# A change to a kernel

A Trainium2 kernel in Tile for eight cores. Each change is traced through the code before it is run; then its result is given, and at the end why.

## The inputs

From the reference program:

~~~python
D_MODEL = 1024
BATCH = 1
SEQ = 128
DEPTH = 1
DEC_BATCH = 1
DEC_SEQ = 1024
PAST_LEN = 256
GRID_W = 64
CONV_CH = D_MODEL
CONV_W = 31
CONV_PAD = CONV_W // 2
RET_HEADS = 4
RET_DK = 256
RET_DV = 512
RET_QK_W = RET_HEADS * RET_DK
RET_V_W = RET_HEADS * RET_DV
CHUNK = 128
MLP_W = 4 * D_MODEL
PROJ_W = 2 * CONV_CH + 2 * RET_QK_W + 2 * RET_V_W + 2 * D_MODEL
ROPE_BASE = 10000.0
EPS = 1e-6
kernel_name = "hybrid_conformer_retention_dit_step"
_drawn_inputs = setup_float32
def setup_float32(seed: int = 0) -> dict:
    key = jax.random.key(0)
    ks = jax.random.split(key, 24)
    f32 = jnp.float32
    def nrm(k, shape, scale):
        return jax.random.normal(k, shape, f32) * scale
    base_logit = jnp.log(2.0 ** (5.0 + jnp.arange(RET_HEADS, dtype=f32)) - 1.0)
    return {
        "x_prompt": nrm(ks[0], (BATCH, SEQ, D_MODEL), 1.0),
        "x_sample": nrm(ks[1], (DEC_BATCH, DEC_SEQ, D_MODEL), 1.0),
        "c": nrm(ks[2], (DEC_BATCH, D_MODEL), 1.0),
        "state_ret": nrm(ks[3], (DEC_BATCH, DEPTH, 2, RET_HEADS, RET_DK, RET_DV), 0.05),
        "c_ctx": nrm(ks[4], (D_MODEL,), 1.0),
        "norm1_g": 1.0 + nrm(ks[5], (DEPTH, D_MODEL), 0.02),
        "norm2_g": 1.0 + nrm(ks[6], (DEPTH, D_MODEL), 0.02),
        "w_mod": nrm(ks[7], (DEPTH, D_MODEL, 6 * D_MODEL), D_MODEL ** -0.5),
        "b_mod": nrm(ks[8], (DEPTH, 6 * D_MODEL), 0.02),
        "w_in": nrm(ks[9], (DEPTH, D_MODEL, PROJ_W), D_MODEL ** -0.5),
        "conv_dw": nrm(ks[10], (DEPTH, CONV_W, CONV_CH), CONV_W ** -0.5),
        "conv_b": nrm(ks[11], (DEPTH, CONV_CH), 0.02),
        "conv_norm_g": 1.0 + nrm(ks[12], (DEPTH, CONV_CH), 0.02),
        "w_conv_out": nrm(ks[13], (DEPTH, CONV_CH, D_MODEL), CONV_CH ** -0.5),
        "ret_decay_logit": base_logit[None, None, :] + nrm(ks[14], (DEPTH, 2, RET_HEADS), 0.1),
        "w_ret_out": nrm(ks[15], (DEPTH, RET_V_W, D_MODEL), RET_V_W ** -0.5),
        "w_out": nrm(ks[16], (DEPTH, D_MODEL, D_MODEL), D_MODEL ** -0.5),
        "w_mlp1": nrm(ks[17], (DEPTH, D_MODEL, MLP_W), D_MODEL ** -0.5),
        "w_mlp2": nrm(ks[18], (DEPTH, MLP_W, D_MODEL), MLP_W ** -0.5),
        "final_norm_g": 1.0 + nrm(ks[19], (D_MODEL,), 0.02),
    }
def setup_float32(seed=0):
    import zlib
    import numpy as np
    out = dict(_drawn_inputs(seed))
    spreads = {}
    factors = {'state_ret': 200.0,
     'norm1_g': 4.45,
     'norm2_g': 9.152,
     'conv_b': 8.0,
     'conv_norm_g': 69.12,
     'final_norm_g': 19.579}
    for name, (base, spread) in spreads.items():
        noise = np.random.default_rng([zlib.crc32(name.encode()), seed]).standard_normal(out[name].shape)
        drawn = base * np.exp(spread * noise) if base else spread * noise
        out[name] = __import__('jax').numpy.asarray(drawn.astype(out[name].dtype))
    for name, factor in factors.items():
        out[name] = (out[name] * factor).astype(out[name].dtype)
    return out
def setup_inputs():
    return {k: jnp.asarray(v).astype(jnp.bfloat16) for k, v in setup_float32(0).items()}
~~~

## The kernel

This version passes the check below. Parts that the changes do not touch are left out, as marked.

~~~python
import ml_dtypes
import numpy as np
from concourse import mybir, bass
# ... lines 4 to 9 stand in the diff
        "c_ctx": (ALLAX,),
        "w_mod": (None, ALLAX, None),
        "conv_dw": (None, None, ALLAX),
        "conv_b": (None, ALLAX),
        "ret_decay_logit": (None, None, H2),
        "state_ret": (None, None, None, H2, None, "hbm"),
    }
def _tables():
    t = np.arange(1024)
    row = (t // 64).astype(np.float32)
    col = (t % 64).astype(np.float32)
    inv = 10000.0 ** (-np.arange(64, dtype=np.float32) / 64)
    ang = np.concatenate([row[None, :] * inv[:, None], col[None, :] * inv[:, None]], axis=0)
    cs = np.concatenate([np.cos(ang), np.sin(ang)], axis=1).astype(np.float32)
# ... lines 24 to 26 left out
    idx = np.concatenate([
        np.maximum(d, 0), np.maximum(-d, 0), (d >= 0) * 1.0, (d <= 0) * 1.0,
        np.broadcast_to(i + 1, (128, 128)), np.broadcast_to(128 - i, (128, 128)),
        127 - j, j, np.full((128, 1), 128.0), np.zeros((128, 1)),
        np.eye(128),
    ], axis=1).astype(np.float32)
    return cs.astype(ml_dtypes.bfloat16), idx.astype(ml_dtypes.bfloat16)
def kernel(tc, ins, outs):
    nc = tc.nc
    bf = mybir.dt.bfloat16
    f32 = mybir.dt.float32
    A = mybir.ActivationFunctionType
    ALU = mybir.AluOpType
    AX = mybir.AxisListType
    PE_TAPS = [14] + [t for t in range(31) if t % 2 == 0 and t != 14]
    DVE_TAPS = [15] + [t for t in range(31) if t % 2 == 1 and t != 15]
    T = 1152
    EPS = 1e-6
    cs_np, idx_np = _tables()
    cs_d = nc.inline_tensor(cs_np, name="ropetab")
    idx_d = nc.inline_tensor(idx_np, name="idxtab")
    state_d = nc.dram_tensor("state_recv", [8, 128, 1024], bf)
    pid = nc.sync.partition_id()
    w_in = ins["w_in"][0].rearrange("(k p) n -> p k n", p=128)
    def act(out, in_, func, **kw):
        return nc.scalar.activation(out, in_, func, **kw)
    from contextlib import ExitStack
# ... lines 54 to 79 stand in the diff
            return ps.tile(shape, dt, name="mm", tag="mm")
        magr = al("magr", [128, 8, 32], f32, 0, 0)
        mbgr = al("mbgr", [128, 8, 64], f32, 0, 8)
        a_r = al("a_r", [128, 8, 144], bf, 0, 8)
        y_r = al("y_r", [128, 8, 288], bf, 0, 8)
        rg_r = al("rg_r", [128, 8, 288], bf, 0, 8)
        bg_r = al("bg_r", [128, 8, 288], bf, 0, 10)
        ccg = (tc.collective(
            replica_groups=G,
            shared_outs=[magr[:], mbgr[:], a_r[:], y_r[:], rg_r[:], bg_r[:], state_d[:, :, :]],
            sems=7))
        cc = ccg.__enter__()
        def gather(i, out, src, pat="R p f -> S p R f", **kw):
            inc = cc.remote_dma_broadcast_einops(out, src, remote_sem=cc.sems[i], repeat=pat, **kw)
            cc.wait_inc(cc.sems[i], inc, acquire=[out])
        def a2a(i, out, src):
# ... lines 96 to 103 stand in the diff
        def load_x(t):
            xt = al(f"xt{t}", [128, 1024], bf, 0, 0)
            src = ins["x_sample"][0, t * 128:(t + 1) * 128, :] if t < 8 else ins["x_prompt"][0]
            nc.sync.dma_start(out=xt[:], in_=src)
            xts.append(xt)
        for t in range(4):
            load_x(t)
        identb = al("identb", [128, 128], bf, 0, 14)
        nc.scalar.dma_start(out=identb[:], in_=idx_d[:, 772:900])
        vec = al("vec", [112, 128], bf, 0, 0)
        for lo, hi, ap in ((0, 48, ins["b_mod"][0]), (48, 56, ins["norm1_g"][0]), (56, 64, ins["norm2_g"][0]),
                           (64, 72, ins["conv_norm_g"][0]), (72, 80, ins["final_norm_g"])):
            nc.gpsimd.dma_start(out=vec[lo:hi, :], in_=ap.rearrange("(a b) -> a b", b=128))
        nc.gpsimd.dma_start(out=vec[80:81, :], in_=ins["conv_b"][:, :])
        nc.gpsimd.dma_start(out=vec[81:112, :], in_=ins["conv_dw"][0])
        idx = al("idx", [128, 772], bf, 0, 1)
        dl = al("dl", [128, 2], bf, 0, 1)
        nc.scalar.preload_act_table_set("natural_log_exp_and_others")
        ones = al("ones", [128, 128], bf, 0, 14)
        nc.gpsimd.memset(ones[:], 1.0)
        epst = al("epst", [128, 1], f32, 0, 14)
        nc.gpsimd.memset(epst[:], EPS)
# ... lines 126 to 132 stand in the diff
        msch.__enter__()
        ce = al("ce", [128, 2], f32, 0, 0)
        act(ce[:], cT[:], A.Exp, scale=-1.0)
        nc.vector.tensor_scalar(ce[:], ce[:], 1.0, None, ALU.add)
        nc.vector.reciprocal(ce[:], ce[:])
        csil = al("csil", [128, 2], bf, 0, 2)
        nc.vector.tensor_tensor(csil[:], ce[:], cT[:], ALU.mult)
        def modpart(lo, hi, gi, recv, nm):
            n = hi - lo
            p = psum([128, 512])
            for k in range(n):
                nc.tensor.matmul(p[:, 2 * k:2 * k + 2], lhsT=wmod[:, (lo + k) * 128:(lo + k + 1) * 128], rhs=csil[:], start=True, stop=True)
# ... lines 145 to 148 left out
        ss = al("ss", [128, 9], f32, 0, 0)
        rr = al("rr", [128, 9], f32, 0, 0)
        jks = [al(f"junk{q}", [128, 1024], bf, 0, 0) for q in range(4)]
        dgr = al("dgr", [128, 9, 128], bf, 0, 0)
        xhT = al("xhT", [128, 8, T], bf, 0, 7)
        def sq_act(t):
            act(jks[t % 4][:], xts[t][:], A.Square, accum_out=ss[:, t:t + 1])
        def sq_dve(t):
            nc.vector.scalar_tensor_tensor(jks[t % 4][:], xts[t][:], 1.0, xts[t][:], ALU.mult, ALU.mult, accum_out=ss[:, t:t + 1])
        def rstd1(g0, g1):
            act(rr[:, g0:g1], ss[:, g0:g1], A.Ln, scale=1.0 / 1024, bias=epst[:])
            act(rr[:, g0:g1], rr[:, g0:g1], A.Exp, scale=-0.5)
        def mkdiag(g0, g1):
            for t in range(g0, g1):
                nc.vector.tensor_scalar(dgr[:, t], identb[:], rr[:, t:t + 1], None, ALU.mult)
        mA_own = modpart(0, 16, 0, magr, "mA")
        nc.vector.tensor_copy(wA[0:1, 0:1], mA_own[0:1, 0:1])
        nc.sync.dma_start(out=wAv[:, :, 0:128], in_=w_in[:, :, bass.ds(pid * 128, 128)])
# ... lines 167 to 231 stand in the diff
        nc.sync.dma_start(out=wAv[:, :, 256:512], in_=w_in[:, :, bass.ds(pid * 256 + 4096, 256)])
        nc.sync.dma_start(out=wBv[:, :, 0:256], in_=w_in[:, :, bass.ds(h * 256 + 2048, 256)])
        s0 = []
        for dr in range(2):
            st = al(f"s0_{dr}", [128, 2, 256], bf, 0, 6)
            nc.sync.dma_start(out=st[:], in_=ins["state_ret"][0, 0, dr, 0].rearrange("(t p) e -> p t e", p=128))
            s0.append(st)
        wC = wtile(0, 7)
        wCv = wC[:].rearrange("p (k n) -> p k n", k=8)
        nc.sync.dma_start(out=wCv[:, :, 0:256], in_=w_in[:, :, bass.ds(pid * 256 + 6144, 256)])
        nc.sync.dma_start(out=wCv[:, :, 256:512], in_=w_in[:, :, bass.ds(pid * 256 + 8192, 256)])
        xo = al("xo", [128, 1024], bf, 0, 5)
        xop = al("xop", [16, 1024], bf, 0, 5)
        nc.sync.dma_start(out=xo[:], in_=ins["x_sample"][0, bass.ds(pid * 128, 128), :])
        nc.sync.dma_start(out=xop[:], in_=ins["x_prompt"][0, bass.ds(pid * 16, 16), :])
        def load_cols(w, kt, ncol, c0, a, b):
            wt = wtile(a, b)
            wv = wt[:].rearrange("p (k n) -> p k n", k=kt)
            nc.sync.dma_start(out=wv, in_=w.rearrange("(k p) n -> p k n", p=128)[:, :, c0:c0 + ncol])
            return wv
        def load_w2(cs, a):
            r = []
            for c in cs:
                wt = wtile(a, 13)
                wv = wt[:].rearrange("p (k n) -> p k n", k=4)
                nc.sync.dma_start(out=wv, in_=ins["w_mlp2"][0].rearrange("(k p) n -> p k n", p=128)[:, c * 4:(c + 1) * 4, :])
                r.append(wv)
# ... lines 259 to 264 stand in the diff
            p = psum([128, 512])
            for k in range(8):
                nc.tensor.matmul(p[:, 0:n], lhsT=wv[:, k, c0:c0 + 128], rhs=xhT[:, k, t0:t0 + n], start=(k == 0), stop=(k == 7))
            cb(p[:, 0:n], t0, n)
# ... lines 269 to 329 stand in the diff
        PT = al("PT", [128, 9, 128], bf, 4, 6)
        y_s = al("y_s", [128, 8, 2, 144], bf, 6, 7)
        sout = al("sout", [128, 2, 2, 256], bf, 3, 6)
        v = al("v", [128, 9, 256], bf, 3, 6)
        order = [8, 0, 7, 1, 6, 2, 5, 3, 4]
        for t in order:
            p = psum([128, 512])
            for k in range(8):
                nc.tensor.matmul(p[:, 0:256], lhsT=xhT[:, k, t * 128:(t + 1) * 128], rhs=wAv[:, k, 256:512], start=(k == 0), stop=(k == 7))
            act(v[:, t], p[:, 0:256], A.Copy)
        def ktrans(n):
            p = psum([128, 1024], bf)
            for d in range(2):
                nc.tensor.transpose(p[:, d * 128:(d + 1) * 128], kT[:, d, n * 128:(n + 1) * 128], identb[:])
            nc.vector.tensor_scalar(kx[0][:, n], p[:, 0:256], kdec[:, 0:1], None, ALU.mult)
            act(kx[1][:, n], p[:, 0:256], A.Copy, scale=kdec[:, 1:2])
        def supd(dr, n):
            p = psum([128, 2, 256])
            for d in range(2):
                nc.tensor.matmul(p[:, d], lhsT=kx[dr][:, n, d * 128:(d + 1) * 128], rhs=v[:, n], start=True, stop=True)
# ... lines 350 to 353 left out
        Sb[0][0] = s0[0]
        Sb[1][7] = s0[1]
        prev = [s0[0], s0[1]]
        for st in range(7):
            for dr in range(2):
                n = st if dr == 0 else 7 - st
                p = supd(dr, n)
                nx = Sx[dr][st % 2]
                nc.vector.scalar_tensor_tensor(nx[:], prev[dr][:], sdec[:, dr:dr + 1], p[:], ALU.mult, ALU.add)
                nb = al(f"Sb{dr}_{st}", [128, 2, 256], bf, 3, 6)
# ... lines 364 to 370 stand in the diff
            for d in range(2):
                eng = nc.gpsimd if dr == 0 else nc.vector
                eng.tensor_tensor(
                    qx[:, d].rearrange("p (n i) -> p n i", i=128), qT[:, d, 0:1024].rearrange("p (n i) -> p n i", i=128),
                    qdec[dr][:].unsqueeze(1).broadcast_to([128, 8, 128]), ALU.mult)
# ... lines 376 to 382 stand in the diff
            pv_ = p[:, 0:n].rearrange("p (r w) -> p r w", w=w)
            av = aT[:, t0:t0 + n].rearrange("p (r w) -> p r w", w=w)
            for q, t in enumerate(PE_TAPS):
                s = t - 15
# ... lines 387 to 392 stand in the diff
            for t in DVE_TAPS:
                s = t - 15
                lo, hi = max(0, -s), w - max(0, s)
                if s == 0:
                    nc.vector.tensor_scalar(acc[:, t0:t0 + n], aT[:, t0:t0 + n], dwh[:, t:t + 1], cbv, ALU.mult, ALU.add)
                else:
                    nc.vector.scalar_tensor_tensor(accv[:, :, lo:hi], av[:, :, lo + s:hi + s], dwh[:, t:t + 1], accv[:, :, lo:hi], ALU.mult, ALU.add)
        for (t0, n, w), p in zip(SEG, pconv):
            pp = p[:, 0:n]
            if n == 512:
                nc.vector.tensor_tensor(a_s[:, t0 // 128:t0 // 128 + 4, 0:128], acc[:, t0:t0 + n].rearrange("p (s i) -> p s i", i=128), pp.rearrange("p (s i) -> p s i", i=128), ALU.add)
# ... lines 404 to 424 stand in the diff
                mms = [(v[:, n, e * 128:(e + 1) * 128], PT[:, n])]
                if n < 8:
                    for dr in range(2):
                        for d in range(2):
                            mms.append((Sb[dr][n][:, d, e * 128:(e + 1) * 128], qd_T[dr][:, d, n * 128:(n + 1) * 128]))
                for q, (l, r) in enumerate(mms):
                    nc.tensor.matmul(p[:, e, 0:128], lhsT=l, rhs=r, start=(q == 0), stop=(q == len(mms) - 1))
            if n < 8:
                act(y_s[:, n, :, 0:128], p[:, :, 0:128], A.Copy)
            else:
                for e in range(2):
                    act(y_s[:, :, e, 128:144], p[:, e, 0:128].rearrange("p (s i) -> p s i", i=16), A.Copy)
        for dr in range(2):
            p = supd(dr, 8)
            act(sout[:, dr], p[:], A.Copy)
        a2a(3, y_r[:], y_s[:].rearrange("p s e t -> p s (e t)"))
        w1 = [load_cols(ins["w_mlp1"][0], 8, 512, c * 512, 7, 12) for c in range(0, 5)]
        rg_s = al("rg_s", [128, 8, 2, 144], bf, 7, 7)
        bg_s = al("bg_s", [128, 8, 2, 144], bf, 7, 7)
        sqa = al("sqa", [128, 8, NT], bf, 7, 8)
        ra = al("ra", [128, NT], bf, 7, 8)
        an = al("an", [128, 8, NT], bf, 7, 8)
        sqy = al("sqy", [128, 16, NT], bf, 7, 8)
        mu = al("mu", [128, 4, NT], f32, 7, 8)
        mub = al("mub", [128, 4, NT], bf, 7, 8)
        rs = al("rs", [128, 4, NT], f32, 7, 8)
        rsb = al("rsb", [128, 4, NT], bf, 7, 8)
        an2 = al("an2", [128, 8, NT], bf, 7, 9)
        yb = al("yb", [128, 16, NT], bf, 7, 10)
        gather(6, state_d[:, :, :], sout[:].rearrange("p a b c -> p (a b c)"), "R p f -> S R p f")
        def gates(dst, c0, fn, scl, gi, recv):
            for e in range(2):
                def cb(p, t0, n, e=e, dst=dst, fn=fn, scl=scl):
                    if t0 < 1024:
                        act(dst[:, t0 // 128:t0 // 128 + 4, e, 0:128], p.rearrange("p (s i) -> p s i", i=128), fn, scale=scl)
                    else:
                        act(dst[:, :, e, 128:144], p.rearrange("p (s i) -> p s i", i=16), fn, scale=scl)
                proj(wCv, c0 + e * 128, cb)
            a2a(gi, recv[:], dst[:].rearrange("p s e t -> p s (e t)"))
        def rstd(dst, src, scale, tmp):
            act(tmp, src, A.Ln, scale=scale, bias=epst[:])
            act(dst, tmp, A.Exp, scale=-0.5)
        yv = y_r[:].rearrange("p r (e t) -> p (r e) t", t=NT)
        def statmm():
            nc.vector.tensor_tensor(sqa[:], a_r[:], a_r[:], ALU.mult)
            nc.vector.tensor_tensor(sqy[:], yv, yv, ALU.mult)
            p = psum([128, 512])
            for k in range(8):
                nc.tensor.matmul(p[:, 0:NT], lhsT=ones[:], rhs=sqa[:, k], start=(k == 0), stop=(k == 7))
            raf = tmpp.tile([128, NT], f32, name="raf", bufs=1)
            rstd(ra[:], p[:, 0:NT], 1.0 / 1024, raf[:])
            for hp in range(2):
                pm = psum([128, 2, 256])
                pq = psum([128, 2, 256])
                for q in range(2):
                    hh = hp * 2 + q
                    for k in range(4):
                        nc.tensor.matmul(pm[:, q, 0:NT], lhsT=ones[:], rhs=yv[:, hh * 4 + k], start=(k == 0), stop=(k == 3))
                    for k in range(4):
                        nc.tensor.matmul(pq[:, q, 0:NT], lhsT=ones[:], rhs=sqy[:, hh * 4 + k], start=(k == 0), stop=(k == 3))
                m_ = mu[:, hp * 2:hp * 2 + 2]
                r_ = rs[:, hp * 2:hp * 2 + 2]
                nc.vector.tensor_scalar(m_, pm[:, :, 0:NT], 1.0 / 512, None, ALU.mult)
                nc.vector.tensor_copy(mub[:, hp * 2:hp * 2 + 2], m_)
                nc.vector.tensor_tensor(r_, m_, m_, ALU.mult)
                nc.vector.scalar_tensor_tensor(r_, pq[:, :, 0:NT], 1.0 / 512, r_, ALU.mult, ALU.subtract)
                nc.vector.tensor_scalar(r_, r_, 0.0, None, ALU.max)
            rstd(rsb[:], rs[:], 1.0, rs[:])
        gates(rg_s, 0, A.Silu, 1.0, 4, rg_r)
        statmm()
        gates(bg_s, 256, A.Tanh, 0.5, 5, bg_r)
        nc.vector.tensor_tensor(an[:], a_r[:], ra[:].unsqueeze(1).broadcast_to([128, 8, NT]), ALU.mult)
        for k in range(8):
            act(an2[:, k], an[:, k], A.Silu, scale=gcn[:, k:k + 1])
        bshape = [128, 4, 4, NT]
        y4 = yv.rearrange("p (h k) t -> p h k t", h=4)
        yn = sqy
        yn4 = yn[:].rearrange("p (h k) t -> p h k t", h=4)
        nc.vector.tensor_tensor(yn4, y4, mub[:].unsqueeze(2).broadcast_to(bshape), ALU.subtract)
        nc.vector.tensor_tensor(yn4, yn4, rsb[:].unsqueeze(2).broadcast_to(bshape), ALU.mult)
        nc.vector.tensor_tensor(yb[:], yn[:], rg_r[:].rearrange("p r (e t) -> p (r e) t", t=NT), ALU.mult)
        mbf = al("mbf", [128, 64], f32, 7, 14)
        nc.vector.tensor_reduce(mbf[:], mbgr[:].rearrange("p r f -> p f r"), axis=AX.X, op=ALU.add)
        mB = mbf[:].rearrange("p (n c) -> p n c", c=2)
        mB2 = al("mB2", [128, 32, 2], f32, 7, 14)
        nc.vector.tensor_tensor(mB2[:], mB, vT[:, 16:48].unsqueeze(2).broadcast_to([128, 32, 2]), ALU.add)
        A2 = al("A2", [128, 8, 2], f32, 7, 14)
        nc.vector.scalar_tensor_tensor(A2[:], mB2[:, 16:24], 1.0, bc2(g2n), ALU.add, ALU.mult)
        G1h = al("G1h", [128, 8, 2], f32, 7, 14)
        nc.vector.tensor_scalar(G1h[:], mB2[:, 0:8], 0.5, None, ALU.mult)
        B2 = mB2[:, 8:16]
        G2 = mB2[:, 24:32]
        SP = ((0, 0, 128), (1, 128, 144))
        w1 += [load_cols(ins["w_mlp1"][0], 8, 512, c * 512, 8, 12) for c in range(5, 8)]
        bgv = bg_r[:].rearrange("p r (e t) -> p (r e) t", t=NT)
        zA = al("zA", [128, 8, NT], f32, 9, 10)
        for n in range(8):
            p = psum([128, 512])
            for k in range(8):
                nc.tensor.matmul(p[:, 0:NT], lhsT=wco[n // 4][:, k, (n % 4) * 128:(n % 4 + 1) * 128], rhs=an2[:, k], start=(k == 0), stop=(k == 7))
            nc.vector.scalar_tensor_tensor(zA[:, n], bgv[:, n], 1.0, p[:, 0:NT], ALU.add, ALU.mult)
        z = al("z", [128, 8, NT], bf, 10, 11)
        for n in range(8):
            p = psum([128, 512])
            for k in range(16):
                nc.tensor.matmul(p[:, 0:NT], lhsT=wro[n // 2][:, k, (n % 2) * 128:(n % 2 + 1) * 128], rhs=yb[:, k], start=(k == 0), stop=(k == 15))
            zt = tmpp.tile([128, NT], f32, name="zt", bufs=2)
            nc.vector.scalar_tensor_tensor(zt[:], bgv[:, 8 + n], 1.0, p[:, 0:NT], ALU.add, ALU.mult)
            nc.vector.tensor_tensor(z[:, n], zt[:], zA[:, n], ALU.add)
        w2 = load_w2(range(0, 8), 11)
        x2 = al("x2", [128, 8, NT], f32, 11, 13)
        sq2 = al("sq2", [128, 8, NT], bf, 11, 11)
        for n in range(8):
            p = psum([128, 512])
            for k in range(8):
                nc.tensor.matmul(p[:, 0:NT], lhsT=wo[n // 4][:, k, (n % 4) * 128:(n % 4 + 1) * 128], rhs=z[:, k], start=(k == 0), stop=(k == 7))
            for c, a, b in SP:
                nc.vector.scalar_tensor_tensor(x2[:, n, a:b], p[:, a:b], G1h[:, n, c:c + 1], xT[:, n, a:b], ALU.mult, ALU.add)
            act(sq2[:, n], x2[:, n], A.Square)
        p = psum([128, 512])
        for k in range(8):
            nc.tensor.matmul(p[:, 0:NT], lhsT=ones[:], rhs=sq2[:, k], start=(k == 0), stop=(k == 7))
        r2 = al("r2", [128, NT], f32, 11, 11)
        rstd(r2[:], p[:, 0:NT], 1.0 / 1024, r2[:])
        h2 = al("h2", [128, 8, NT], bf, 11, 12)
        for k in range(8):
            ht = tmpp.tile([128, NT], f32, name="ht", bufs=2)
            nc.vector.tensor_tensor(ht[:], x2[:, k], r2[:], ALU.mult)
            for c, a, b in SP:
                if c == 0:
                    act(h2[:, k, a:b], ht[:, a:b], A.Identity, scale=A2[:, k, c:c + 1], bias=B2[:, k, c:c + 1])
                else:
                    nc.vector.tensor_scalar(h2[:, k, a:b], ht[:, a:b], A2[:, k, c:c + 1], B2[:, k, c:c + 1], ALU.mult, ALU.add)
        hid = al("hid", [128, 32, NT], bf, 12, 13)
        for n in range(32):
            p = psum([128, 512])
            for k in range(8):
                nc.tensor.matmul(p[:, 0:NT], lhsT=w1[n // 4][:, k, (n % 4) * 128:(n % 4 + 1) * 128], rhs=h2[:, k], start=(k == 0), stop=(k == 7))
            rl = tmpp.tile([128, NT], bf, name="rl", bufs=3)
            act(rl[:], p[:, 0:NT], A.Relu)
            nc.vector.tensor_tensor(hid[:, n], rl[:], rl[:], ALU.mult)
        xg = al("xg", [128, 8, NT], bf, 13, 14)
        sq3 = al("sq3", [128, 8, NT], bf, 13, 14)
        pt = psum([128, 1024], bf)
        ptp = psum([128, 1024], bf)
        pr = psum([128, 512])
        for n in range(8):
            p = psum([128, 512])
            for k in range(32):
                nc.tensor.matmul(p[:, 0:NT], lhsT=w2[k // 4][:, k % 4, n * 128:(n + 1) * 128], rhs=hid[:, k], start=(k == 0), stop=(k == 31))
            x3 = tmpp.tile([128, NT], f32, name="x3", bufs=2)
            for c, a, b in SP:
                nc.vector.scalar_tensor_tensor(x3[:, a:b], p[:, a:b], G2[:, n, c:c + 1], x2[:, n, a:b], ALU.mult, ALU.add)
            act(sq3[:, n], x3[:], A.Square)
            nc.vector.tensor_scalar(xg[:, n], x3[:], gfn[:, n:n + 1], None, ALU.mult)
        for n in range(8):
            nc.tensor.matmul(pr[:, 0:1], lhsT=sq3[:, n, 0:128], rhs=ones[:, 0:1], start=(n == 0), stop=(n == 7))
        for n in range(8):
            nc.tensor.matmul(pr[0:16, 1:2], lhsT=sq3[:, n, 128:144], rhs=ones[:, 0:1], start=(n == 0), stop=(n == 7))
        for n in range(8):
            nc.tensor.transpose(pt[:, n * 128:(n + 1) * 128], xg[:, n, 0:128], identb[:])
            nc.tensor.transpose(ptp[0:16, n * 128:(n + 1) * 128], xg[:, n, 128:144], identb[:])
        r3 = al("r3", [128, 2], f32, 14, 14)
        rstd(r3[:, 0:1], pr[:, 0:1], 1.0 / 1024, r3[:, 0:1])
        act(r3[0:16, 1:2], pr[0:16, 1:2], A.Ln, scale=1.0 / 1024, bias=epst[0:16])
        act(r3[0:16, 1:2], r3[0:16, 1:2], A.Exp, scale=-0.5)
        fo = al("fo", [128, 1024], bf, 14, 14)
        fop = al("fop", [16, 1024], bf, 14, 14)
        nc.vector.tensor_scalar(fo[:, 0:512], pt[:, 0:512], r3[:, 0:1], None, ALU.mult)
        act(fo[:, 512:1024], pt[:, 512:1024], A.Copy, scale=r3[:, 0:1])
        nc.vector.tensor_scalar(fop[:], ptp[0:16, :], r3[0:16, 1:2], None, ALU.mult)
        so = outs[2]
        for R in range(8):
            hh, half = R // 2, R % 2
            for dr in range(2):
                nc.sync.dma_start(
                    out=so[0, 0, dr, hh, :, half * 256:(half + 1) * 256].rearrange("(t p) e -> p t e", p=128),
                    in_=state_d[R, :, dr * 512:(dr + 1) * 512].rearrange("p (t e) -> p t e", t=2))
        ccg.__exit__(None, None, None)
        fr = al("fr", [128, 8, 1024], bf, 14, 14)
        frp = al("frp", [128, 1024], bf, 14, 14)
        cc = es.enter_context(tc.collective(replica_groups=G, shared_outs=[fr[:], frp[:]], sems=2))
        gather(0, fr[:], fo[:])
        gather(1, frp[:], fop[:], "R p f -> S (R p) f")
        for R in range(8):
            nc.sync.dma_start(out=outs[1][0, R * 128:(R + 1) * 128, :], in_=fr[:, R])
        nc.sync.dma_start(out=outs[0][0], in_=frp[:])
~~~

## The check

Each version is built for the chip and then run in the instruction-level simulator with its race detector on. The run must end, and the outputs must be finite and agree with the reference within bounds. A version can fail by a data race, a semaphore race, a deadlock, NaN or inf, wrong values, a read of memory that it has not written, or a refusal by the build. The simulator fills memory that was never written with NaN and refuses most reads of bytes that still belong to an earlier tile. Tile gives a tile its slot at its first write; tiles of one tag take their slots in the order in which the code first writes them, while other ready work may be reordered; a deadlock over slots is found when the kernel is built.

## Change 1, to the kernel above

~~~diff
--- before.py
+++ after.py
@@ -4,6 +4,28 @@
 G = [list(range(8))]
 H2 = ("core_a", "core_b")
 ALLAX = ("core_a", "core_b", "hbm")
+OFF = {
+    'vT': 0, 'identb': 448, 'ones': 704, 'epst': 960, 'bg_r': 992, 'w6': 5600, 'w7': 13792, 'w8': 21984,
+    'w9': 30176, 'w4': 38368, 'w5': 46560, 'y_r': 54752, 'rg_r': 59360, 'a_r': 63968, 'mbgr': 66272, 'mB': 68320,
+    'mA': 68576, 'xhT': 68704, 'w3': 87136, 'mbf': 95328, 'mB2': 95584, 'A2': 95840, 'G1h': 95904, 'w10': 95968,
+    'w11': 104160, 'qT': 112352, 'kT': 116960, 'aT': 121568, 'xT': 123872, 's0_0': 126176, 's0_1': 127200, 'M': 95328,
+    'qd0': 128224, 'qd1': 128480, 'kdec': 95840, 'sdec': 95872, 'w12': 112352, 'w13': 126176, 'w14': 134368, 'w15': 142560,
+    'w16': 150752, 'acc': 128736, 'diag': 133344, 'xo': 137440, 'xop': 139488, 'dwh': 141536, 'w2': 95904, 'w17': 68704,
+    'w18': 76896, 'w19': 85088, 'kx0': 141664, 'kx1': 146272, 'cst': 104096, 'w1': 150880, 'v': 159072, 'yb': 158944,
+    'S0_0': 163680, 'S0_1': 165728, 'S1_0': 167776, 'S1_1': 169824, 'sout': 171872, 'Sb0_0': 173920, 'Sb1_0': 174944, 'Sb0_1': 175968,
+    'Sb1_1': 176992, 'Sb0_2': 178016, 'Sb1_2': 179040, 'Sb0_3': 180064, 'Sb1_3': 181088, 'Sb0_4': 182112, 'Sb1_4': 183136, 'Sb0_5': 184160,
+    'Sb1_5': 185184, 'Sb0_6': 186208, 'Sb1_6': 187232, 'wmod': 159072, 'w20': 992, 'w21': 9184, 'w22': 17376, 'w23': 25568,
+    'w24': 33760, 'w25': 41952, 'w26': 50144, 'w27': 58336, 'x2': 158944, 'rawk': 108192, 'qx0': 150880, 'qx1': 154976,
+    'PT': 188256, 'a_s': 190560, 'an2': 120544, 'csil': 112288, 'hid': 95968, 'y_s': 192864, 'sqy': 163552, 'zA': 54752,
+    'gt': 123872, 'sqa': 168160, 'an': 170464, 'mu': 172768, 'rs': 175072, 'z': 120544, 'h2': 163552, 'xg': 66528,
+    'sq3': 68832, 'idx': 141664, 'mub': 177376, 'rsb': 178528, 'mt0': 143232, 'mt1': 143744, 'ra': 122848, 'dl': 112320,
+    'lg': 144256, 'tmp2': 144288, 'dlf': 144320, 'fr': 992, 'rg_s': 179680, 'bg_s': 184288, 'rawq': 108192, 'dgr': 5600,
+    'sq2': 165856, 'xt0': 7904, 'xt1': 9952, 'xt2': 12000, 'xt3': 14048, 'junk0': 16096, 'junk1': 18144, 'junk2': 20192,
+    'junk3': 22240, 'xt4': 24288, 'xt5': 26336, 'xt6': 28384, 'xt7': 30432, 'xt8': 32480, 'ttk0': 123872, 'ttk1': 171360,
+    'ttk2': 173408, 'ttk3': 175456, 'ttq0': 123872, 'ttq1': 190560, 'ttq2': 192608, 'ttq3': 194656, 'fo': 17376, 'fop': 19424,
+    'frp': 21472, 'magr': 34528, 'r2': 66528, 'vec': 35552, 'magf': 35808, 'ss': 35936, 'rr': 36000, 'A1': 36064,
+    'B1': 36128, 'cT': 36192, 'ce': 36224, 'r3': 23520,
+}
 def input_shard_spec():
     return {
         "c": (None, ALLAX),
@@ -54,26 +76,12 @@
     with ExitStack() as es:
         arena = es.enter_context(tc.sbuf_pool(name="arena", bufs=1))
         tmpp = es.enter_context(tc.sbuf_pool(name="tmpp", bufs=2))
-        placed = []
-        LIM = 201 * 1024
-        def al(name, shape, dt, s0, s1, top=False):
+        def al(name, shape, dt, s0, s1):
             n = 4 if dt == f32 else 2
             for d in shape[1:]:
                 n *= d
             n = (n + 31) // 32 * 32
-            live = sorted((o, m) for (o, m, a, b) in placed if a <= s1 and s0 <= b)
-            if top:
-                off = LIM - n
-                for (o, m) in reversed(live):
-                    if o < off + n and off < o + m:
-                        off = o - n
-            else:
-                off = 0
-                for (o, m) in live:
-                    if o < off + n and off < o + m:
-                        off = o + m
-            assert 0 <= off <= LIM - n, (name, off, n)
-            placed.append((off, n, s0, s1))
+            off = OFF[name]
             return arena.tile(shape, dt, name=name, offset=off)
         ps = es.enter_context(tc.psum_pool(name="ps", bufs=8))
         def psum(shape, dt=f32):
@@ -96,8 +104,8 @@
             inc = cc.remote_dma_broadcast_einops(out, src, remote_sem=cc.sems[i], rearrange="R P S F -> S P R F")
             cc.wait_inc(cc.sems[i], inc, acquire=[out])
         cT = al("cT", [128, 2], bf, 0, 0)
-        nc.sync.dma_start(out=cT[:, 0:1], in_=ins["c"][0].rearrange("(p o) -> p o", o=1))
-        nc.sync.dma_start(out=cT[:, 1:2], in_=ins["c_ctx"].rearrange("(p o) -> p o", o=1))
+        nc.scalar.dma_start(out=cT[:, 0:1], in_=ins["c"][0].rearrange("(p o) -> p o", o=1))
+        nc.scalar.dma_start(out=cT[:, 1:2], in_=ins["c_ctx"].rearrange("(p o) -> p o", o=1))
         wmod = al("wmod", [128, 6144], bf, 0, 2)
         nc.sync.dma_start(out=wmod[:, 0:2048], in_=ins["w_mod"][0, :, 0:2048])
         xts = []
@@ -126,7 +134,7 @@
         wn = [0]
         def wtile(a, b):
             wn[0] += 1
-            return al(f"w{wn[0]}", [128, 4096], bf, a, b, top=True)
+            return al(f"w{wn[0]}", [128, 4096], bf, a, b)
         wA = wtile(0, 3)
         wAv = wA[:].rearrange("p (k n) -> p k n", k=8)
         msch = tc.manual_schedule(engines={mybir.EngineType.PE, mybir.EngineType.DVE, mybir.EngineType.Activation})
@@ -167,65 +175,12 @@
         nc.sync.dma_start(out=wAv[:, :, 128:256], in_=w_in[:, :, bass.ds(pid * 128 + 1024, 128)])
         for t in range(4, 9):
             load_x(t)
-        vT = al("vT", [128, 112], f32, 0, 14)
-        pv = psum([128, 1024], bf)
-        nc.tensor.transpose(pv[:, 0:112], vec[:], identb[0:112, 0:112])
-        sq_act(0)
-        sq_dve(1)
-        sq_act(2)
-        sq_dve(3)
-        rstd1(0, 4)
-        nc.vector.tensor_copy(vT[:], pv[:, 0:112])
-        g1n, g2n, gcn, gfn = vT[:, 48:56], vT[:, 56:64], vT[:, 64:72], vT[:, 72:80]
-        cbv = vT[:, 80:81]
-        mkdiag(0, 4)
-        magf = al("magf", [128, 32], f32, 0, 0)
-        A1 = al("A1", [128, 8, 2], f32, 0, 0)
-        B1 = al("B1", [128, 8, 2], f32, 0, 0)
-        def bc2(ap):
-            return ap.unsqueeze(2).broadcast_to([128, 8, 2])
-        nc.vector.tensor_reduce(magf[:], magr[:].rearrange("p r f -> p f r"), axis=AX.X, op=ALU.add)
-        mA = magf[:].rearrange("p (n c) -> p n c", c=2)
-        nc.vector.tensor_tensor(A1[:], mA[:, 8:16], bc2(vT[:, 8:16]), ALU.add)
-        nc.vector.scalar_tensor_tensor(A1[:], A1[:], 1.0, bc2(g1n), ALU.add, ALU.mult)
-        nc.vector.tensor_tensor(B1[:], mA[:, 0:8], bc2(vT[:, 0:8]), ALU.add)
-        def evac(k, dst, p, c):
-            if k % 2 == 0:
-                nc.vector.tensor_scalar(dst, p, A1[:, k, c:c + 1], B1[:, k, c:c + 1], ALU.mult, ALU.add)
-            else:
-                act(dst, p, A.Identity, scale=A1[:, k, c:c + 1], bias=B1[:, k, c:c + 1])
-        def tr4(t0, k):
-            p = psum([128, 512])
-            for q in range(4):
-                nc.tensor.matmul(p[:, q * 128:(q + 1) * 128], lhsT=xts[t0 + q][:, k * 128:(k + 1) * 128], rhs=dgr[:, t0 + q], start=True, stop=True)
-            evac(k, xhT[:, k, t0 * 128:t0 * 128 + 512], p[:], 0)
-        for k in range(8):
-            tr4(0, k)
-            if k == 3:
-                sq_act(4)
-                sq_dve(5)
-            if k == 7:
-                sq_act(6)
-                sq_dve(7)
-                rstd1(4, 8)
-                sq_act(8)
-                rstd1(8, 9)
-        mkdiag(4, 9)
-        for k in range(8):
-            tr4(4, k)
-        for kk in range(2):
-            p = psum([128, 512])
-            for k in range(4):
-                nc.tensor.matmul(p[:, k * 128:(k + 1) * 128], lhsT=xts[8][:, (kk * 4 + k) * 128:(kk * 4 + k + 1) * 128], rhs=dgr[:, 8], start=True, stop=True)
-            for k in range(4):
-                evac(kk * 4 + k, xhT[:, kk * 4 + k, 1024:1152], p[:, k * 128:(k + 1) * 128], 1)
-        msch.__exit__(None, None, None)
         h = pid // 2
         wB = wtile(0, 4)
         wBv = wB[:].rearrange("p (k n) -> p k n", k=8)
         nc.sync.dma_start(out=wBv[:, :, 256:512], in_=w_in[:, :, bass.ds(h * 256 + 3072, 256)])
-        nc.scalar.dma_start(out=idx[:], in_=idx_d[:, 0:772])
-        nc.gpsimd.dma_start(out=dl[:], in_=ins["ret_decay_logit"][0].rearrange("a b -> b a").broadcast_to([128, 2]))
+        nc.sync.dma_start(out=idx[:], in_=idx_d[:, 0:772])
+        nc.sync.dma_start(out=dl[:], in_=ins["ret_decay_logit"][0].rearrange("a b -> b a").broadcast_to([128, 2]))
         cst = al("cst", [128, 2048], bf, 0, 4)
         nc.sync.dma_start(out=cst[:], in_=cs_d[:, :])
         nc.sync.dma_start(out=wmod[:, 2048:6144], in_=ins["w_mod"][0, :, 2048:6144])
@@ -259,6 +214,38 @@
             return r
         wco = [load_cols(ins["w_conv_out"][0], 8, 512, c * 512, 1, 9) for c in range(2)]
         wro = [load_cols(ins["w_ret_out"][0], 16, 256, c * 256, 1, 10) for c in range(4)]
+        vT = al("vT", [128, 112], f32, 0, 14)
+        pv = psum([128, 1024], bf)
+        nc.tensor.transpose(pv[:, 0:112], vec[:], identb[0:112, 0:112])
+        sq_act(0)
+        sq_dve(1)
+        sq_act(2)
+        sq_dve(3)
+        rstd1(0, 4)
+        nc.vector.tensor_copy(vT[:], pv[:, 0:112])
+        g1n, g2n, gcn, gfn = vT[:, 48:56], vT[:, 56:64], vT[:, 64:72], vT[:, 72:80]
+        cbv = vT[:, 80:81]
+        mkdiag(0, 4)
+        magf = al("magf", [128, 32], f32, 0, 0)
+        A1 = al("A1", [128, 8, 2], f32, 0, 0)
+        B1 = al("B1", [128, 8, 2], f32, 0, 0)
+        def bc2(ap):
+            return ap.unsqueeze(2).broadcast_to([128, 8, 2])
+        nc.vector.tensor_reduce(magf[:], magr[:].rearrange("p r f -> p f r"), axis=AX.X, op=ALU.add)
+        mA = magf[:].rearrange("p (n c) -> p n c", c=2)
+        nc.vector.tensor_tensor(A1[:], mA[:, 8:16], bc2(vT[:, 8:16]), ALU.add)
+        nc.vector.scalar_tensor_tensor(A1[:], A1[:], 1.0, bc2(g1n), ALU.add, ALU.mult)
+        nc.vector.tensor_tensor(B1[:], mA[:, 0:8], bc2(vT[:, 0:8]), ALU.add)
+        def evac(k, dst, p, c):
+            if k % 2 == 0:
+                nc.vector.tensor_scalar(dst, p, A1[:, k, c:c + 1], B1[:, k, c:c + 1], ALU.mult, ALU.add)
+            else:
+                act(dst, p, A.Identity, scale=A1[:, k, c:c + 1], bias=B1[:, k, c:c + 1])
+        def tr4(t0, k):
+            p = psum([128, 512])
+            for q in range(4):
+                nc.tensor.matmul(p[:, q * 128:(q + 1) * 128], lhsT=xts[t0 + q][:, k * 128:(k + 1) * 128], rhs=dgr[:, t0 + q], start=True, stop=True)
+            evac(k, xhT[:, k, t0 * 128:t0 * 128 + 512], p[:], 0)
         CH = [(0, 512), (512, 512), (1024, 128)]
         def proj1(wv, c0, ch, cb):
             t0, n = CH[ch]
@@ -269,61 +256,86 @@
         def proj(wv, c0, cb):
             for ch in range(3):
                 proj1(wv, c0, ch, cb)
-        gt = al("gt", [128, T], bf, 1, 1)
-        aT = al("aT", [128, T], bf, 1, 5)
-        for ch in range(3):
+        gt = al("gt", [128, T], bf, 0, 1)
+        aT = al("aT", [128, T], bf, 0, 6)
+        def ugproj(ch):
             proj1(wAv, 128, ch, lambda p, t0, n: act(gt[:, t0:t0 + n], p, A.Tanh, scale=0.5))
             proj1(wAv, 0, ch, lambda p, t0, n: nc.vector.scalar_tensor_tensor(aT[:, t0:t0 + n], gt[:, t0:t0 + n], 1.0, p, ALU.add, ALU.mult))
-        lg = al("lg", [128, 2], f32, 1, 1)
-        tmp2 = al("tmp2", [128, 2], f32, 1, 1)
-        dlf = al("dlf", [128, 2], f32, 1, 1)
+        qT = al("qT", [128, 2, T], bf, 0, 6)
+        kT = al("kT", [128, 2, T], bf, 0, 6)
+        cosT, sinT = cst[:, 0:1024], cst[:, 1024:2048]
+        def qkproj(dstT, c0, scl, ch, raw):
+            for d in range(2):
+                def cb(p, t0, n, d=d):
+                    if t0 < 1024:
+                        act(raw[:, d, t0:t0 + n], p, A.Copy, scale=scl)
+                    else:
+                        act(dstT[:, d, 1024:1152], p, A.Copy, scale=scl)
+                proj1(wBv, c0 + d * 128, ch, cb)
+        def rope(dstT, raw, tt, a):
+            b = a + 512
+            nc.vector.tensor_tensor(tt[0][:, a:b], raw[:, 0, a:b], cosT[:, a:b], ALU.mult)
+            nc.vector.tensor_tensor(tt[1][:, a:b], raw[:, 1, a:b], sinT[:, a:b], ALU.mult)
+            nc.vector.tensor_tensor(dstT[:, 0, a:b], tt[0][:, a:b], tt[1][:, a:b], ALU.subtract)
+            nc.vector.tensor_tensor(tt[2][:, a:b], raw[:, 1, a:b], cosT[:, a:b], ALU.mult)
+            nc.vector.tensor_tensor(tt[3][:, a:b], raw[:, 0, a:b], sinT[:, a:b], ALU.mult)
+            nc.vector.tensor_tensor(dstT[:, 1, a:b], tt[2][:, a:b], tt[3][:, a:b], ALU.add)
+        rawk = al("rawk", [128, 2, 1024], bf, 0, 2)
+        for k in range(8):
+            tr4(0, k)
+        sq_act(4)
+        sq_dve(5)
+        sq_act(6)
+        sq_dve(7)
+        rstd1(4, 8)
+        sq_act(8)
+        rstd1(8, 9)
+        mkdiag(4, 9)
+        ugproj(0)
+        qkproj(kT, 256, 1.0 / 16, 0, rawk)
+        for k in range(8):
+            tr4(4, k)
+        for kk in range(2):
+            p = psum([128, 512])
+            for k in range(4):
+                nc.tensor.matmul(p[:, k * 128:(k + 1) * 128], lhsT=xts[8][:, (kk * 4 + k) * 128:(kk * 4 + k + 1) * 128], rhs=dgr[:, 8], start=True, stop=True)
+            for k in range(4):
+                evac(kk * 4 + k, xhT[:, kk * 4 + k, 1024:1152], p[:, k * 128:(k + 1) * 128], 1)
+        ugproj(1)
+        ugproj(2)
+        qkproj(kT, 256, 1.0 / 16, 1, rawk)
+        qkproj(kT, 256, 1.0 / 16, 2, rawk)
+        msch.__exit__(None, None, None)
+        lg = al("lg", [128, 2], f32, 0, 1)
+        tmp2 = al("tmp2", [128, 2], f32, 0, 1)
+        dlf = al("dlf", [128, 2], f32, 0, 1)
         nc.vector.tensor_copy(dlf[:], dl[:])
         nc.vector.scalar_tensor_tensor(tmp2[:], dlf[:], -1.0, dlf[:], ALU.mult, ALU.max)
         act(tmp2[:], tmp2[:], A.Exp, scale=-1.0)
         act(tmp2[:], tmp2[:], A.Ln, bias=1.0)
         nc.vector.scalar_tensor_tensor(lg[:], dlf[:], 0.0, tmp2[:], ALU.min, ALU.subtract)
-        M = al("M", [128, 128], f32, 1, 6)
-        mt = [al(f"mt{dr}", [128, 128], f32, 1, 1) for dr in range(2)]
+        M = al("M", [128, 128], f32, 0, 6)
+        mt = [al(f"mt{dr}", [128, 128], f32, 0, 1) for dr in range(2)]
         qdec = []
-        kdec = al("kdec", [128, 2], f32, 1, 6)
-        sdec = al("sdec", [128, 2], f32, 1, 6)
+        kdec = al("kdec", [128, 2], f32, 0, 6)
+        sdec = al("sdec", [128, 2], f32, 0, 6)
         for dr in range(2):
             act(mt[dr][:], idx[:, dr * 128:(dr + 1) * 128], A.Exp, scale=lg[:, dr:dr + 1])
             nc.gpsimd.tensor_tensor(mt[dr][:], mt[dr][:], idx[:, 256 + dr * 128:384 + dr * 128], ALU.mult)
-            qd = al(f"qd{dr}", [128, 128], bf, 1, 6)
+            qd = al(f"qd{dr}", [128, 128], bf, 0, 6)
             act(qd[:], idx[:, 512 + dr * 128:640 + dr * 128], A.Exp, scale=lg[:, dr:dr + 1])
             qdec.append(qd)
             act(kdec[:, dr:dr + 1], idx[:, 768 + dr:769 + dr], A.Exp, scale=lg[:, dr:dr + 1])
             act(sdec[:, dr:dr + 1], idx[:, 770:771], A.Exp, scale=lg[:, dr:dr + 1])
         nc.gpsimd.tensor_tensor(M[:], mt[0][:], mt[1][:], ALU.add)
-        dwh = al("dwh", [128, 31], f32, 1, 5)
+        dwh = al("dwh", [128, 31], f32, 0, 5)
         nc.vector.tensor_scalar(dwh[:], vT[:, 81:112], 0.5, None, ALU.mult)
-        diag = al("diag", [128, len(PE_TAPS), 128], bf, 1, 5)
+        diag = al("diag", [128, len(PE_TAPS), 128], bf, 0, 5)
         for q, t in enumerate(PE_TAPS):
             nc.gpsimd.tensor_scalar(diag[:, q], identb[:], dwh[:, t:t + 1], None, ALU.mult)
-        qT = al("qT", [128, 2, T], bf, 2, 6)
-        kT = al("kT", [128, 2, T], bf, 2, 6)
-        cosT, sinT = cst[:, 0:1024], cst[:, 1024:2048]
-        def qkproj(dstT, c0, scl, sg):
-            raw = al(f"raw{c0}", [128, 2, 1024], bf, sg, sg)
-            for ch in range(3):
-                for d in range(2):
-                    def cb(p, t0, n, d=d):
-                        if t0 < 1024:
-                            act(raw[:, d, t0:t0 + n], p, A.Copy, scale=scl)
-                        else:
-                            act(dstT[:, d, 1024:1152], p, A.Copy, scale=scl)
-                    proj1(wBv, c0 + d * 128, ch, cb)
-            tt = [al(f"rt{q}_{c0}", [128, 1024], bf, sg, sg) for q in range(4)]
-            for a in (0, 512):
-                b = a + 512
-                nc.vector.tensor_tensor(tt[0][:, a:b], raw[:, 0, a:b], cosT[:, a:b], ALU.mult)
-                nc.vector.tensor_tensor(tt[1][:, a:b], raw[:, 1, a:b], sinT[:, a:b], ALU.mult)
-                nc.vector.tensor_tensor(dstT[:, 0, a:b], tt[0][:, a:b], tt[1][:, a:b], ALU.subtract)
-                nc.vector.tensor_tensor(tt[2][:, a:b], raw[:, 1, a:b], cosT[:, a:b], ALU.mult)
-                nc.vector.tensor_tensor(tt[3][:, a:b], raw[:, 0, a:b], sinT[:, a:b], ALU.mult)
-                nc.vector.tensor_tensor(dstT[:, 1, a:b], tt[2][:, a:b], tt[3][:, a:b], ALU.add)
-        qkproj(kT, 256, 1.0 / 16, 2)
+        ttk = [al(f"ttk{q}", [128, 1024], bf, 2, 2) for q in range(4)]
+        for a in (0, 512):
+            rope(kT, rawk, ttk, a)
         modpart(16, 48, 1, mbgr, "mB")
         kx = [al(f"kx{dr}", [128, 9, 256], bf, 2, 6) for dr in range(2)]
         Sx = [[al(f"S{dr}_{q}", [128, 2, 256], f32, 3, 6) for q in range(2)] for dr in range(2)]
@@ -364,7 +376,12 @@
                 act(nb[:], nx[:], A.Copy)
                 Sb[dr][n + 1 if dr == 0 else n - 1] = nb
                 prev[dr] = nx
-        qkproj(qT, 0, 1.0, 4)
+        rawq = al("rawq", [128, 2, 1024], bf, 4, 4)
+        ttq = [al(f"ttq{q}", [128, 1024], bf, 4, 4) for q in range(4)]
+        for ch in range(3):
+            qkproj(qT, 0, 1.0, ch, rawq)
+        for a in (0, 512):
+            rope(qT, rawq, ttq, a)
         qd_T = []
         for dr in range(2):
             qx = al(f"qx{dr}", [128, 2, 1024], bf, 4, 6)
@@ -376,7 +393,7 @@
             qd_T.append(qx)
         SEG = ((0, 512, 64), (512, 512, 64), (1024, 128, 128))
         a_s = al("a_s", [128, 8, 144], bf, 5, 7)
-        acc = al("acc", [128, T], f32, 5, 5)
+        acc = al("acc", [128, T], f32, 1, 6)
         pconv = []
         for (t0, n, w) in SEG:
             p = psum([128, 512])
@@ -387,6 +404,21 @@
                 lo, hi = max(0, -s), w - max(0, s)
                 nc.tensor.matmul(pv_[:, :, lo:hi], lhsT=diag[:, q], rhs=av[:, :, lo + s:hi + s], start=(q == 0), stop=(q == len(PE_TAPS) - 1), skip_group_check=True)
             pconv.append(p)
+        NT = 144
+        xT = al("xT", [128, 8, NT], bf, 5, 11)
+        for hf in range(2):
+            p = psum([128, 4, 256], bf)
+            for k in range(4):
+                kk = hf * 4 + k
+                nc.tensor.transpose(p[:, k, 0:128], xo[:, kk * 128:(kk + 1) * 128], identb[:])
+                nc.tensor.transpose(p[:, k, 128:144], xop[:, kk * 128:(kk + 1) * 128], identb[0:16, 0:16])
+            act(xT[:, hf * 4:hf * 4 + 4], p[:, :, 0:144], A.Copy)
+        wo = [load_cols(ins["w_out"][0], 8, 512, c * 512, 5, 11) for c in range(2)]
+        for n in [8, 3, 4, 2, 5, 1, 6, 0, 7]:
+            p = psum([128, 512])
+            for d in range(2):
+                nc.tensor.matmul(p[:, 0:128], lhsT=kT[:, d, n * 128:(n + 1) * 128], rhs=qT[:, d, n * 128:(n + 1) * 128], start=(d == 0), stop=(d == 1))
+            nc.vector.tensor_tensor(PT[:, n], p[:, 0:128], M[:], ALU.mult)
         for (t0, n, w) in ((0, 1024, 64), (1024, 128, 128)):
             accv = acc[:, t0:t0 + n].rearrange("p (r w) -> p r w", w=w)
             av = aT[:, t0:t0 + n].rearrange("p (r w) -> p r w", w=w)
@@ -404,21 +436,6 @@
             else:
                 nc.vector.tensor_tensor(a_s[:, :, 128:144], acc[:, t0:t0 + n].rearrange("p (s i) -> p s i", i=16), pp.rearrange("p (s i) -> p s i", i=16), ALU.add)
         a2a(2, a_r[:], a_s[:])
-        NT = 144
-        xT = al("xT", [128, 8, NT], bf, 5, 11)
-        for hf in range(2):
-            p = psum([128, 4, 256], bf)
-            for k in range(4):
-                kk = hf * 4 + k
-                nc.tensor.transpose(p[:, k, 0:128], xo[:, kk * 128:(kk + 1) * 128], identb[:])
-                nc.tensor.transpose(p[:, k, 128:144], xop[:, kk * 128:(kk + 1) * 128], identb[0:16, 0:16])
-            act(xT[:, hf * 4:hf * 4 + 4], p[:, :, 0:144], A.Copy)
-        wo = [load_cols(ins["w_out"][0], 8, 512, c * 512, 5, 11) for c in range(2)]
-        for n in [8, 3, 4, 2, 5, 1, 6, 0, 7]:
-            p = psum([128, 512])
-            for d in range(2):
-                nc.tensor.matmul(p[:, 0:128], lhsT=kT[:, d, n * 128:(n + 1) * 128], rhs=qT[:, d, n * 128:(n + 1) * 128], start=(d == 0), stop=(d == 1))
-            nc.vector.tensor_tensor(PT[:, n], p[:, 0:128], M[:], ALU.mult)
         for n in [8, 3, 4, 2, 5, 1, 6, 0, 7]:
             p = psum([128, 2, 256])
             for e in range(2):
~~~

### Trace

1. The hunks, in order.
- `OFF` replaces the first-fit search; `al` now looks up `OFF[name]`, and `top` goes.
- `cT` loads move from the sync queue to the scalar queue; `wtile` drops `top`.
- The stage-0 block (`vT`, squares, `mkdiag`, `tr4`) moves below the loads of `wB`, `idx`, `dl`, `cst`, `wC`, `xo`, `wco`, `wro`. `idx` and `dl` move to sync.
- `ugproj`, `qkproj`, `rope` become per-chunk and enter the manual schedule; `rawk`, `rawq`, `ttk`, `ttq` are new names.
- `acc` gets stages (1,6). The `xT`, `wo` and `PT` blocks move above the DVE taps; `pconv` holds three `mm` banks meanwhile.

2. Does every `al` name have an entry? `wn` counts wA=1, wB=2, wC=3, wco=4,5, wro=6..9, wo=10,11, first five w1 = 12..16, next three 17..19, w2 = 20..27. All are present, as are `rsb`, `ttk0..3`, `ttq0..3`, `Sb0_0..Sb1_6`, `mA`, `mB`, `fr`, `frp`. No missing key.

3. Space: the highest end is `y_s`, 192864 + 4608 = 197472. The `tmpp` tags add 576 + 3·1152 + 864 = 4896, giving 202368 bytes. The Trainium skill puts usable SBUF at about 208 KiB (212992), so more than 10 KiB remains.

4. Do long-lived remote targets get overlaid early? `bg_r` 992..5600, `y_r` 54752..59360, `rg_r` ..63968, `a_r` ..66272, `mbgr` ..68320. `dgr` starts at 5600 and `mA` ends at 68704, where `xhT` starts. Nothing overlays these before their reads: `zA` takes `y_r` after `yn4`, w20 takes `bg_r` after the z loop, w27 takes `zA`, `rg_r`, `a_r` and 256 bytes of `mbgr` after `mbf`. Closed.

5. Middle region. `idx` 141664..143232, `mt` to 144256, `lg`, `tmp2`, `dlf` to 144352; `kx0` 141664..146272 covers them. `kx` is written in `ktrans`, after the decay tables in the code. `ttk0` 123872..125920 lies on `gt` (..126176), whose last read is `ugproj(2)`. `ttk1..3` run 171360..177504, starting where `wmod` (159072 + 12288) ends, and lie on `S1_1`, `sout` and early `Sb`, which come later. `ttq1..3` 190560..196704 lie on `a_s` and `y_s`, first written after `rope(qT...)`. `qx0`, `qx1` 150880..159072 lie on wA, whose last reader is the `v` projection, earlier in the code. In order.

6. Late region. w10 95968..104160 covers wB and 64 bytes of `cst`; w11 reaches 112352, over `rawq`, `csil`, `dl`. All are last read by `rope(qT)` or before, and `wo` loads after it. w12 112352..120544 covers `qT` and most of `kT`; its load stands after the last y product. w13..w16 run 126176..134368..142560..150752..158944, over `s0`, `qd`, `acc`, `diag`, `xo`, `kx` and `qx`, all finished at `a2a(3, ...)`. `an` 170464..172768 overlaps `sout` from 171872; `gather(6, ...)` reads `sout` first. `xg` and `sq3` lie on w17, read only by the `hid` loop before them. `hid` lies on wo, `fr` on w20, w21 and w22, after use.

7. The one inversion: `wro` loads now stand before the stage-0 compute. w6 5600..13792 covers `dgr` and xt0..xt2; w7 ..21984 covers xt2, xt3, `junk0..2`; w8 ..30176 covers `junk2..3`, xt4..xt6; w9 ..38368 covers xt6..xt8, `magr`, `vec`, `ss`, `rr`, `magf`, `A1`, `B1`, `cT`, `ce`. Do the weights overwrite x before it is used? xt0..xt8 are written by sync loads that precede them, so they hold their bytes, and each `wro` load must wait until all readers of the overlapped xt tiles have released them.

8. Does that wait close a cycle? w6 needs xt0..2 released: they need `tr4(0, 0..7)`, which need `dgr`, which needs `rr`, `ss`, `junk`. Those tiles are not yet written when w6 first waits. Each has a different name; if w6 merely waits, `junk0`, `ss`, `rr`, `dgr`, `magf`, `A1`, `B1` take free bytes, since no weight has its slot yet. w7 cannot slip ahead of `junk0`, because xt2 and xt3 still sit in its range until the `tr4(0, k)` loop, after squares 0..3. w8 is held by xt4..6, w9 by xt6..8, both until the second transposes. `A1` and `magf` are written before `evac`, so before w9 can start. If instead overlapping tiles were bound to code order of first writes, `dgr` would wait for w6 and the build would find a cycle. The printed lines give each tile its own name, and order is stated only within a tag, so this remains a risk and not a proven fault.

9. Is a load that stage 0 needs stuck behind the waiting w6 on sync? Before `wro` in the code come wmod, all xt, wA, wB, `idx`, `dl`, `cst`, wC, `s0`, `xo`, wco. `idx` and `dl` moved to sync ahead of `wro`. wco at 38368..54752 touches nothing of stage 0. The next sync loads, wo, come much later. No compute that frees xt or `dgr` waits on anything behind w6.

10. Manual order. PE: the `modpart` matmuls, pv transpose, `tr4(0,0..7)`, `ugproj(0)`, kT chunk 0, `tr4(4,..)`, xts[8], `ugproj(1)`, `ugproj(2)`, chunks 1 and 2. DVE runs `mkdiag(4, 9)` after the even evacuations and needs `rstd1` from ACT; ACT runs `sq_act(4)` after its odd evacuations. `sq_dve(5)` and `sq_dve(7)` precede `mkdiag` on DVE and need only x. `ugproj(0)` reads columns 0..511, written by `tr4(0, k)`; chunk 2 reads 1024..1151, written by the kk loop before it. No engine waits on a later instruction of its own.

11. `pconv` holds 3 of 8 banks across two xT tiles and nine PT tiles. Five banks remain, each freed by one ACT copy or one DVE multiply by `M`, neither of which needs `pconv`. The `pconv` readers need `acc`, which needs only `aT` and `dwh`. No cycle, and each group owns its bank as before.

12. Values: `rope` is the same arithmetic on the same halves; columns 1024..1151 go straight into `dstT`; `raw` has the same scale. `PT` reads `kT`, `qT`, `M` after they are written; `NT` is defined before `xT` and all later uses. `dl` and `idx` are bf16 to bf16, so the HWDGE has no cast, which the Trainium skill reserves for GpSimd. `cT` on scalar is likewise a plain load.

13. Weighing: the table agrees with the lifetimes byte for byte, and the order changes keep every producer ahead of its reader. The riskiest new access is w6..w9 loaded ahead of the stage-0 tiles under them; it closes through xt0..xt8, which hold those ranges until `tr4` is done. The remaining way to fail is a slot cycle at build between these weights and `dgr`, `junk` or `A1`. A pass is the likelier forecast, with deadlock as the alternative.

Verdict before the run: it passes the check (chance of passing: 62 in 100).

### Result

The version deadlocked.

~~~text
concourse.bass_interp.DeadlockException: Deadlock detected!
Tile w6_219 (needed by I-220, InstDMACopy from kernel.py::205) is waiting for a slot of tag 'offset=5600 bytes=8192 bufs=1 align_bytes=32' of pool 'arena' (bufs=1); live tiles on the bytes of that tag's free slots: xt0_119, xt1_121, xt2_123.
Tile w7_221 (needed by I-222, InstDMACopy from kernel.py::205) is waiting for a slot of tag 'offset=13792 bytes=8192 bufs=1 align_bytes=32' of pool 'arena' (bufs=1); live tiles on the bytes of that tag's free slots: xt2_123, xt3_125.
Tile w8_223 (needed by I-224, InstDMACopy from kernel.py::205) is waiting for a slot of tag 'offset=21984 bytes=8192 bufs=1 align_bytes=32' of pool 'arena' (bufs=1); live tiles on the bytes of that tag's free slots: xt4_185, xt5_187, xt6_189.
Tile w9_225 (needed by I-226, InstDMACopy from kernel.py::205) is waiting for a slot of tag 'offset=30176 bytes=8192 bufs=1 align_bytes=32' of pool 'arena' (bufs=1); live tiles on the bytes of that tag's free slots: magr_105, xt6_189, xt7_191, xt8_193.
Tile w10_986 (needed by I-987, InstDMACopy from kernel.py::205) is waiting for a slot of tag 'offset=95968 bytes=8192 bufs=1 align_bytes=32' of pool 'arena' (bufs=1); live tiles on the bytes of that tag's free slots: cst_199, w2_195.
Tile w25_1660 (needed by I-1661, InstDMACopy from kernel.py::212) is waiting for a slot of tag 'offset=41952 bytes=8192 bufs=1 align_bytes=32' of pool 'arena' (bufs=1); live tiles on the bytes of that tag's free slots: w4_215, w5_217.
If tiles on the same bytes must be live at the same time, give one of them other bytes, for example with offset= or a larger ring window.
Core 0, ins I-230, InstActivation from kernel.py::74 deadlocked waiting for instruction I-226, InstDMACopy from kernel.py::205 to start in instruction I-230
Core 0, ins I-230, InstActivation from kernel.py::74 deadlocked waiting for instruction I-222, InstDMACopy from kernel.py::205 to start in instruction I-230
[cut]
~~~

## Trying a fix

Step 8 named this cycle and left it open as a risk. `w6_219` to `w9_225` wait for `xt0_119` to `xt8_193` (w9 also for `magr_105`), while I-230, likely `sq_act(0)` with `junk0` and `ss`, waits for I-222 (w7) and I-226 (w9): code order of first writes binds. The moved stage-0 block stands below `wro`.

~~~diff
--- before.py
+++ after.py
@@ -214,5 +214,4 @@
             return r
         wco = [load_cols(ins["w_conv_out"][0], 8, 512, c * 512, 1, 9) for c in range(2)]
-        wro = [load_cols(ins["w_ret_out"][0], 16, 256, c * 256, 1, 10) for c in range(4)]
         vT = al("vT", [128, 112], f32, 0, 14)
         pv = psum([128, 1024], bf)
@@ -307,4 +306,5 @@
         qkproj(kT, 256, 1.0 / 16, 2, rawk)
         msch.__exit__(None, None, None)
+        wro = [load_cols(ins["w_ret_out"][0], 16, 256, c * 256, 1, 10) for c in range(4)]
         lg = al("lg", [128, 2], f32, 0, 1)
         tmp2 = al("tmp2", [128, 2], f32, 0, 1)
~~~

The four `wro` loads now follow every first write and every last read of the stage-0 tiles on 5600..38368, so their waits point only backwards. They keep the numbers w6 to w9, because `wo` is still created later, and no offset changes. The other printed overlays have their later tile written after the earlier one's last use. The left-out lines and a value or race fault hidden behind the deadlock are the remaining risk; a pass is likely. Chance of passing: 88 in 100.

The patched version passed the check.

The run confirms the cause: with the `wro` loads below `msch.__exit__` the check passes; the patched version was not run on a chip. The patch cures the fault. It gives up only their place ahead of stage 0 in the code. The code shows another place, just before `def evac`, after the last of the first writes under them; no run tested it.

## Why change 1 failed

Tiles placed by offset that overlap keep their first writes in program order, whatever their names, and each waits for the last use of the tiles written earlier on its bytes. So a load holds its range against tiles whose first write stands below it, even while it is still waiting itself. Before the change stage 0 stood above these loads, so no stage-0 first write could wait for one of them.

On a chip. The build stops while the instructions are being ordered, so no program exists and nothing reaches a chip.

The trace in hindsight. Step 8 went wrong. It asked whether the wait closes a cycle, then set the cycle aside with "if w6 merely waits, `junk0`, `ss`, `rr`, `dgr`, `magf`, `A1`, `B1` take free bytes". It leaned, without checking, on the view that separate names leave overlapping tiles unordered and that a waiting load claims nothing. It did name the true rule, code order of first writes, but kept it only as a risk. Its sentence that w7 cannot slip ahead of `junk0` gives only half of the order: `junk0` also waits for w7. Following w7 to xt2, `tr4`, `dgr`, `rr` and `junk0` closes the loop; steps 7 and 8 had already printed each overlap it needs.

Step 8 also left `magr` out of the tiles holding w9. Step 9's claim that nothing freeing xt waits behind w6 falls, because the squares wait for w7 and w9. Step 10's manual order ignored those DMA waits; `sq_dve(5)` and `sq_dve(7)` need more than x, because they write `ss`, which waits for w9. Its sentence "No engine waits on a later instruction of its own" is false as well: `sq_act(0)` waits for w7, and w7 waits for xt2, which `sq_act(2)` on the same engine has yet to read. Step 13 repeats the false closure.

Some smaller slips did not decide the result. Step 1 puts `rope` inside the manual schedule, but its calls stand below `msch.__exit__`, as do the `qkproj` calls for `qT`. Step 11 says that `acc` needs only `aT` and `dwh`; it also needs `cbv`, a column of `vT`, which is written much earlier. In step 6, `fr` (992 to 17376) ends where w22 begins; it is `fo`, `fop`, `frp` and `r3` that lie on w22. The totals in step 3 recount correctly.

To carry over. When a change moves a load earlier in a Tile kernel with fixed offsets, list every tile on its bytes whose first write now stands later in the code. If the load waits for a tile whose last reader depends on one of those later tiles, the build deadlocks.
